# Decoder layer: conv, gated-MLP and pooling mixer, then squared-ReLU MLP

A Trainium2 kernel in raw Bass, and a series of changes to it. Each change is traced through the code, then its result is given.

The kernel runs four passes of 512 prompt tokens, and the last pass also carries 64 sample tokens as a fifth tile. Each pass consumes 88 weight slabs: the sync queue loads them into two `raw` buffers, the scalar engine and GpSimd split them into high and low parts in the four slots of `W`, and the tensor engine forms each product with them from three matmuls. The vector and scalar engines empty PSUM; the vector engine also runs the mixer stages in the order that `mixer_stages` gives, accumulates the MLP in `acc`, and applies the two layer norms together with the scalar engine. For every pass but the last, the final scaling of the output tiles in `xt` is done during the next pass's mixer, after which the sync queue stores them and reloads `xt` and `rows`. Explicit semaphores such as `lo_done`, `slab_used`, `fm_evac`, `e_stats`, `e_norm` and `y_ready` order all of this.

## The inputs

The reference program's inputs, by name, type and shape:

~~~text
x_prompt: float32 [1, 2048, 1024]
x_sample: float32 [8, 8, 1024]
c_prompt: float32 [1, 1024]
c_sample: float32 [8, 1024]
state_conv: float32 [1, 8, 2, 256]
state_pool: float32 [1, 8, 15, 256]
w_ada: float32 [1, 1024, 6144]
b_ada: float32 [1, 6144]
w_in: float32 [1, 1024, 2048]
conv_w: float32 [1, 3, 256]
sgu_g: float32 [1, 512]
sgu_b: float32 [1, 512]
w_s: float32 [1, 8, 128, 128]
b_s: float32 [1, 8, 128]
pool_w: float32 [1, 4, 64, 64]
pool_scale: float32 [1, 256]
w_out: float32 [1, 1024, 1024]
ln1_g: float32 [1, 1024]
ln1_b: float32 [1, 1024]
w_up: float32 [1, 1024, 4096]
w_down: float32 [1, 4096, 1024]
ln2_g: float32 [1, 1024]
ln2_b: float32 [1, 1024]
~~~

## The kernel

This version passes the check below. Parts that the changes do not touch are left out, as marked.

~~~python
from contextlib import ExitStack
import concourse.bass as bass
from concourse import mybir
F32 = mybir.dt.float32
F32R = mybir.dt.float32r
I32 = mybir.dt.int32
ACT = mybir.ActivationFunctionType
ALU = mybir.AluOpType
P = 128
D = 1024
KD = D // P
SEQ = 2048
GT = 512
SUPERS = SEQ // GT
NB, DT = 8, 8
ST = NB * DT
W_CONV, W_GMLP, W_POOL = 256, 512, 256
FF = 4 * D
HEADS = 8
HALF = D // 2
COL_B, COL_C, COL_X = 0, W_CONV, 2 * W_CONV
COL_U = 3 * W_CONV
COL_V = COL_U + W_GMLP
COL_P = COL_V + W_GMLP
CONV_BUF, POOL_BUF = 2, 15
WINDOWS = (2, 4, 8, 16)
ALPHA = 2.0 ** 0.25
EPS = 1e-5
RSQRT_MAGIC = float(0x5F3759DF)
SH1, SC1, G1, SH2, SC2, G2 = range(6)
SLOTS = 4
RAW = 2
N_SLABS = 88
SLAB_FM, SLAB_O, SLAB_UP0 = 4, 16, 24
N_FM = 12
MLP_GROUPS = 16
FM_PARTS = [("c", 0), ("x", 0), ("b", 0), ("pool", 0), ("u", 0), ("pool", 1), ("u", 1),
            ("c", 1), ("x", 1), ("b", 1), ("u", 2), ("u", 3)]
FM_COLS = [{"b": COL_B, "c": COL_C, "x": COL_X, "u": COL_U, "pool": COL_P}[part] + P * c
           for part, c in FM_PARTS]
O_PAIRS = [(0, 1), (2, 3), (6, 7), (4, 5)]
XN_ACT = (0, 1)
V_BANK = [4, 5, 6, 7, 3]
N_ADA = 24
ADA_COLS = 6 * D // N_ADA
ADA_FIRST = 2 * D // ADA_COLS
N_PRE = 3 + 2 + 2 + 2 + 1 + 2 + 1
DVE_STEPS = 176
def bcast(ap, n):
    return ap.partition_broadcast(n)
def o_bank(h, t):
    return (4 + 5 * h + t) % 8
def decoder_layer_kernel(nc, x_prompt, x_sample, c_prompt, c_sample, state_conv, state_pool,
# ... lines 54 to 58 left out
    with ctx:
        ctx.enter_context(nc.allow_non_contiguous_dma(reason="small tables turned by the DMA, once"))
        def sb(name, shape, dt=F32):
            return ctx.enter_context(nc.sbuf_tensor(name, shape, dt))
        def sem(name):
            return ctx.enter_context(nc.semaphore(name))
        W = sb("w_hilo", [P, SLOTS, 2, D], F32R)
        raw = sb("w_raw", [P, RAW, D])
        hT = sb("hT", [P, 2, KD, GT + ST], F32R)
        MH = sb("mixT_hidden", [P, 2, KD, GT + ST], F32R)
# ... lines 69 to 96 left out
        ps = ctx.enter_context(nc.psum_tensor("ps", [P, 8, 512], F32))
# ... lines 98 to 112 left out
        STATES = [(o_conv_p[0, 0], CONV_BUF, 0), (o_conv_s[0].rearrange("b r c -> (b r) c"), NB * CONV_BUF, 1),
# ... lines 114 to 172 left out
        y_ready = sem("y_ready")
        e_stats = sem("e_stats")
        e_norm = sem("e_norm")
        acc_gated = sem("acc_gated")
# ... lines 177 to 188 left out
        def rows_of(t):
            return P if t < 4 else ST
        def tokens(t):
            return slice(P * t, P * t + rows_of(t))
        def chunks(nt):
            return [(0, GT)] if nt == 4 else [(0, (GT + ST) // 2), ((GT + ST) // 2, GT + ST)]
        def fm_bank(f, nt, first=False):
            if nt == 5 or first:
                return 2 * (f % 2)
            return f % 4
        def fm_turns(nt, first):
            return 2 if nt == 5 or first else 4
        def fm_view(bank, nt):
            n = GT if nt == 4 else (GT + ST) // 2
            return ps[:, bank:bank + len(chunks(nt)), 0:n]
        def as_fm(ap, nt):
            return ap[:, 0:GT + (ST if nt == 5 else 0)].rearrange("p (c n) -> p c n", c=len(chunks(nt)))
        def pieces(bank, nt):
            if nt == 4:
                return [(ps[:, bank, 0:GT], 0)]
            n = (GT + ST) // 2
            return [(ps[:, bank, 0:n], 0), (ps[:, bank + 1, 0:GT - n], n),
                    (ps[:, bank + 1, GT - n:n], None)]
        def v_order(nt):
            return [0, 1, 2, 3] if nt == 4 else [4, 0, 1, 2, 3]
        def mixer_stages(nt, first, vector):
            F = [("F", n) for n in range(N_FM)]
            S01, S23 = ("S", [0, 1], 0 if nt == 4 else 1), ("S", [2, 3], 2 if nt == 4 else 3)
            if nt == 5:
                S4 = ("S", [4], 0)
                a = [S4, ("V", 1), F[0], ("V", 1)] if vector else [F[0], S4]
                a += [F[1], F[2]] if not vector else [F[1]]
                a += [S01, ("V", 2)] + ([F[2]] if vector else []) + [S23, F[3], F[4], N(0)]
            elif vector or first:
                a = [F[0], F[1], S01, ("V", 2), F[2], S23, F[3], F[4]]
            else:
                a = F[0:4] + [S01, F[4], S23]
            a += [F[5], F[6], N(1), F[7], ("M", 0), N(2), F[8], ("M", 1), N(3)] + F[9:]
            if first:
                out, u = [], ADA_FIRST
                for x in a:
                    out.append(x)
                    if x[0] == "F":
                        for _ in range(2 if x[1] < 4 else 1):
                            out.append(("A", u))
                            u += 1
                a = out + [("E", u - 1)]
            return [x for x in a if vector or x[0] not in "VN"]
        def N(t):
            return "N", t
        def ada_pieces_after(f):
            return [ADA_FIRST + 2 * f, ADA_FIRST + 2 * f + 1] if f < 4 else [ADA_FIRST + 4 + f]
        def ada_buffer(u):
            b = (u % 4) if u < ADA_FIRST else (u % 2)
            t = (xt if b < 2 else acc)[:, 2 * (b % 2):2 * (b % 2) + 2, :]
            return t.rearrange("p t (a n) -> p (t a) n", a=4)
        def ada_bias(u):
            return gs[0:1 + NB, ADA_COLS * (u % 4):ADA_COLS * (u % 4) + ADA_COLS]
        x0_tile = [acc[:, 4, :], rows[:, 1, :], rows[:, 0, :], rows[:, 2, :]]
        def down_bank(nt, parity, j):
            return 4 + (2 * nt * parity + j) % 4
# ... lines 250 to 255 left out
        def _(sp):
# ... lines 257 to 275 left out
            def x0_load(t):
                sp.dma_start(x0_tile[t], x_prompt[0, P * t:P * t + P, :]).then_inc(x0_loaded, 16)
# ... lines 278 to 294 left out
            for c in range(2):
                sp.dma_start(convw[:, c, :],
                             conv_w[0, :, P * c:P * c + P].rearrange("w p -> p w")).then_inc(s_pre, 16)
            sp.dma_start(pscale[:, :], pool_scale[0].rearrange("(c p) -> p c", p=P)).then_inc(s_pre, 16)
            sp.dma_start(lnT[:, 0, :], ln1_g[0].rearrange("(k p) -> p k", p=P)).then_inc(s_pre, 16)
            sp.dma_start(lnT[:, 1, :], ln1_b[0].rearrange("(k p) -> p k", p=P)).then_inc(s_pre, 16)
# ... lines 301 to 319 left out
            ada_piece(7)
            def slab(s, n, src, sizes, i=None, free=True):
                slot = (n if i is None else i) % RAW
                if free:
                    sp.wait_ge(lo_done, s * N_SLABS + n - RAW + 1)
# ... lines 325 to 328 left out
            def early_slab(s, n, free=True):
                if n < SLAB_FM:
                    slab(s, n, w_in_v[:, 2 * n:2 * n + 2, COL_V:COL_V + W_GMLP], 2, free=free)
                elif n < SLAB_O:
                    col = FM_COLS[n - SLAB_FM]
                    slab(s, n, w_in_v[:, :, col:col + P], KD)
                else:
                    h, k = (n - SLAB_O) // 4, O_PAIRS[(n - SLAB_O) % 4][0]
                    slab(s, n, w_out_v[:, k:k + 2, HALF * h:HALF * h + HALF], 2)
            def load_residual(s):
                for t in range(4):
                    sp.dma_start(xt[:, t, :], x_prompt[0, bass.ds(s * GT + P * t, P), :]
                                 ).then_inc(x_loaded[t], 16)
                sp.dma_start(rows[:, 0, :], bcast(mod_rows[0, G1 * D:G1 * D + D], P)).then_inc(rows_loaded, 16)
                sp.dma_start(rows[:, 1, :], bcast(ln1_g[0], P)).then_inc(rows_loaded, 16)
                sp.dma_start(rows[:, 2, :], bcast(ln1_b[0], P)).then_inc(rows_loaded, 16)
            def load_gs(which):
                for b in range(NB):
                    sp.dma_start(gs[DT * b:DT * b + DT, :],
                                 bcast(mod_rows[1 + b, which * D:which * D + D], DT)).then_inc(gs_loaded, 16)
            def store(s, t):
                sp.wait_ge(y_ready, 4 * s + t + 1)
                if t < 4:
                    dst = y_prompt[0, bass.ds(s * GT + P * t, P), :]
                else:
                    dst = y_sample.rearrange("b t d -> (b t) d")
                sp.dma_start(dst, xt[0:rows_of(t), t, :]).then_inc(y_stored, 16)
            def mixer_slab(s, n):
                early_slab(s, n)
                if 16 <= n < 20:
                    store(s - 1, n - 16)
                if n == 20:
                    sp.wait_ge(y_stored, 64 * s)
                    load_residual(s)
            def mlp_dma(s, nt, last):
                def up(g, f, i, n):
                    slab(s, n, w_up_v[:, :, bass.ds(f * P, P)], KD, i)
                def down(f, i, n):
                    slab(s, n, w_down_v[:, bass.ds(f, 1), :].rearrange("p a n -> p (a n)"), 0, i)
                def next_x(t):
                    if t:
                        sp.wait_ge(xt_tr, 4 * s + 4 + t)
                    sp.dma_start(gs[:, :], x_prompt[0, bass.ds(s * GT + GT + P * t, P), :]).then_inc(gs_x, 16)
                for i in range(2):
                    up(0, i, i, SLAB_UP0 + i)
                for i in range(2):
                    up(1, 2 + i, i, SLAB_UP0 + 2 + i)
                for i in range(2):
                    down(i, i, SLAB_UP0 + 4 + i)
                with sp.Fori(1, 4) as g:
                    for i in range(2):
                        up(g + 1, 2 * g + 2 + i, i, SLAB_UP0 + 2 + 4 * g + i)
                    for i in range(2):
                        down(2 * g + i, i, SLAB_UP0 + 4 + 4 * g + i)
                sp.wait_ge(x1_ready, s + 1)
                sp.dma_start(rows[:, 0, :], bcast(mod_rows[0, G2 * D:G2 * D + D], P)).then_inc(rows_loaded, 16)
                sp.dma_start(rows[:, 1, :], bcast(ln2_g[0], P)).then_inc(rows_loaded, 16)
                sp.dma_start(rows[:, 2, :], bcast(ln2_b[0], P)).then_inc(rows_loaded, 16)
                if last:
                    sp.wait_ge(st_rows, 8)
                    for dst, n, q in STATES:
                        sp.dma_start(dst, gs[0:n, 2 * P * q:2 * P * q + 2 * P]).then_inc(st_stored, 16)
                    sp.wait_ge(st_stored, 16 * len(STATES))
                    load_gs(G2)
                else:
                    next_x(0)
                with sp.Fori(4, 15) as g:
                    for i in range(2):
                        up(g + 1, 2 * g + 2 + i, i, SLAB_UP0 + 2 + 4 * g + i)
                    for i in range(2):
                        down(2 * g + i, i, SLAB_UP0 + 4 + 4 * g + i)
                for i in range(2):
                    down(30 + i, i, 86 + i)
                if not last:
                    for n in range(12):
                        if n in (0, 2, 4):
                            next_x(1 + n // 2)
                        early_slab(s + 1, n)
# ... lines 407 to 426 left out
            mlp_dma(0, 4, False)
            with sp.Fori(1, SUPERS - 1) as s:
                for n in range(12, 24):
                    mixer_slab(s, n)
                mlp_dma(s, 4, False)
            s = SUPERS - 1
            for n in range(12, 16):
                mixer_slab(s, n)
# ... lines 435 to 441 left out
            for t in range(5):
                store(s, t)
            sp.wait_ge(y_stored, 64 * SUPERS + 16)
        @block.gpsimd
        def _(pool):
            count = [0]
            def step(ins):
                count[0] += 1
                ins.then_inc(s_pool0, 1)
                pool.wait_ge(s_pool0, count[0])
            step(pool.memset(ident[:, :], 0.0))
            pool.affine_select(out=ident[:, :], in_=ident[:, :], compare_op=ALU.not_equal, fill=1.0,
                               base=0, pattern=[[-1, P]], channel_multiplier=1).then_inc(s_ident, 1)
            for m in (ln_now, ln_end):
                step(pool.memset(m[0][:, :, :], 1.0))
            pool.memset(raw[:, :, :], 0.0).then_inc(s_prep, 1)
            step(pool.memset(zcarry[:, :, :], 0.0))
            step(pool.memset(pcarry[:, :, :], 0.0))
            for g, w in enumerate(WINDOWS):
                q, c = 64 * (g % 2), g // 2
                step(pool.memset(invw[q:q + 64, c:c + 1], 1.0 / w))
                step(pool.memset(invtab[q:q + 64, c, :], 1.0 / w))
                for t in range(w - 1):
                    step(pool.memset(invtab[q:q + 64, c, t:t + 1], 1.0 / (t + 1)))
            pool.wait_ge(s_corner, 16 * (4 + NB))
            v = raw[0:ST, 0, 2 * P:2 * P + HEADS * ST].rearrange("p (h i) -> p h i", h=HEADS)
            step(pool.affine_select(out=v, in_=v, compare_op=ALU.is_ge, fill=0.0,
                                    base=0, pattern=[[0, HEADS], [1, ST]], channel_multiplier=-1))
            step(pool.tensor_copy(wsS[0:ST, 0, :, :], v))
            step(pool.tensor_tensor(wsS[0:ST, 1, :, :], v, wsS[0:ST, 0, :, :], ALU.subtract))
            v = raw[:, 0, 0:2 * P].rearrange("p (c n) -> p c n", c=2)
            step(pool.tensor_copy(pwT[:, 0, :, :], v))
            step(pool.tensor_tensor(pwT[:, 1, :, :], v, pwT[:, 0, :, :], ALU.subtract))
            v = raw[:, 1, :].rearrange("p (h i) -> p h i", h=HEADS)
            step(pool.affine_select(out=v, in_=v, compare_op=ALU.is_ge, fill=0.0,
                                    base=0, pattern=[[0, HEADS], [1, P]], channel_multiplier=-1))
            step(pool.tensor_copy(wsT[:, 0, :, :], v))
            pool.tensor_tensor(wsT[:, 1, :, :], v, wsT[:, 0, :, :], ALU.subtract).then_inc(s_prep, 1)
            with pool.Fori(0, SUPERS * N_SLABS // SLOTS) as i:
                for j in range(SLOTS):
                    pool.wait_ge(hi_done, SLOTS * i + j + 1)
                    pool.tensor_tensor(W[:, j, 1, :], raw[:, j % RAW, :], W[:, j, 0, :],
                                       ALU.subtract).then_inc(lo_done, 1)
            def gate_acc(t):
                pool.wait_ge(d_evac, 128 * (SUPERS - 1) + 15 * 10 + 2 * t + 2)
                a = acc[0:rows_of(t), t, :]
                pool.tensor_tensor(a, a, rows[:, 0, :] if t < 4 else gs[0:ST, :],
                                   ALU.mult).then_inc(acc_gated, 1)
            def gain(t):
                pool.wait_ge(e_norm, 3 * (SUPERS - 1) + t + 1)
                x = xt[0:rows_of(t), t, :]
                pool.tensor_tensor(x, x, rows[0:rows_of(t), 1, :], ALU.mult).then_inc(y_scaled, 1)
            pool.wait_ge(rows_loaded, 96 * SUPERS)
            pool.wait_ge(gs_loaded, 2 * 16 * NB)
            for t in range(3):
                gate_acc(t)
            gain(0)
            gate_acc(3)
            gain(1)
            gate_acc(4)
            for t in range(2, 5):
                gain(t)
        @block.scalar
        def _(act):
            act.wait_ge(s_cT, 1)
            act.activation(siluT[:, :], ps[:, 0, 0:KD * (1 + NB)], ACT.Silu).then_inc(s_silu, 1)
            def hi_part(s, n, slot=None, turn=None, free=True):
                slot = n % SLOTS if slot is None else slot
                turn = n // RAW if turn is None else turn
# ... lines 511 to 514 left out
            def x_affine(s, t, prologue=False):
                act.wait_ge(xt_tr, 4 * s + t + 1)
                for half in range(2):
                    if t:
                        act.wait_ge(x_split, 8 * s + 2 * t + half - 1)
                    elif not prologue:
                        act.wait_ge(hid_ready, 32 * s - 1 + half)
                    for q in range(4):
# ... lines 523 to 526 left out
                    ins.then_inc(x_tmp, 1)
            def relu2(s, f, i, n, nt, first=False):
                act.wait_ge(slab_used, s * N_SLABS + n + 1)
                if not first:
                    act.wait_ge(hid_ready, s * 32 + f - 1)
                h = as_fm(htmp[:, i, :], nt)
                act.activation(h, fm_view(2 * i, nt), ACT.Relu).then_inc(s_chain_act, 1)
                act.wait_ge(s_chain_act, s * 32 + f + 1)
                act.activation(h, h, ACT.Square).then_inc(relu_done, 1)
            def end_normal(t, count):
                act.wait_ge(e_stats, count)
                r = rows_of(t)
                act.activation(xt[0:r, t, :], xt[0:r, t, :], ACT.Identity, bias=ln_end[2][0:r, t:t + 1],
                               scale=ln_end[1][0:r, t:t + 1]).then_inc(e_norm, 1)
            def super_act(s, nt, first, last):
                def v_normal(t, count):
                    act.wait_ge(v_stats, count)
                    r = rows_of(t)
                    act.activation(ps[0:r, V_BANK[t], :], ps[0:r, V_BANK[t], :], ACT.Identity,
                                   bias=ln_now[2][0:r, t:t + 1], scale=ln_now[1][0:r, t:t + 1]
                                   ).then_inc(v_norm_act, 1)
                def o_normal(t):
                    act.wait_ge(o_stats, s + 1)
                    act.activation(xt[:, t, :], xt[:, t, :], ACT.Identity, bias=ln_now[2][:, t:t + 1],
                                   scale=ln_now[1][:, t:t + 1]).then_inc(xn_act, 1)
                for n in range(SLAB_UP0):
                    if n == 3 and nt == 5:
                        v_normal(4, s + 1)
                    if n == 4:
                        for t in range(4):
                            v_normal(t, s + nt - 3)
                        if not first:
                            for t in (1, 2, 3):
                                end_normal(t, s)
                    hi_part(s, n + SLOTS)
                o_normal(0)
                o_normal(1)
                if first:
                    act.wait_ge(s_mod2, 1)
                for k in range(KD):
                    act.wait_ge(o_tr, 8 * s + k + 1)
                    if k >= 2:
                        act.wait_ge(o_split, 8 * s + k - 1)
                    act.activation(htmp[:, k % 2, 0:GT], ps[:, 4 + 2 * (k % 2), :], ACT.Identity,
                                   bias=bias2[:, k, 0:1], scale=scale2[:, k, 0:1]).then_inc(o_tmp, 1)
                for i in range(2):
                    relu2(s, i, i, SLAB_UP0 + i, nt, first=True)
                    hi_part(s, SLAB_UP0 + SLOTS + i)
                for i in range(2):
                    relu2(s, 2 + i, i, SLAB_UP0 + 2 + i, nt)
                    hi_part(s, SLAB_UP0 + 2 + SLOTS + i)
                for i in range(2):
                    hi_part(s, SLAB_UP0 + 4 + SLOTS + i)
                def ups(g):
                    for i in range(2):
                        n = SLAB_UP0 + 2 + 4 * g + i
                        relu2(s, 2 * g + 2 + i, i, n, nt)
                        hi_part(s, n + SLOTS, slot=2 + i, turn=(SLAB_UP0 + 2 + SLOTS) // RAW + 2 * g)
                with act.Fori(1, 14) as g:
                    ups(g)
                    for i in range(2):
                        hi_part(s, SLAB_UP0 + 4 + 4 * g + i + SLOTS, slot=i,
                                turn=(SLAB_UP0 + 4 + SLOTS) // RAW + 2 * g)
                ups(14)
                if not last:
                    for half in range(2):
                        for t in (2 * half, 2 * half + 1):
                            x_affine(s + 1, t)
                        for i in range(2):
                            hi_part(s, N_SLABS + 2 * half + i)
            act.wait_ge(s_mod1, 1)
            for t in range(4):
                x_affine(0, t, prologue=True)
                hi_part(0, t, free=False)
            super_act(0, 4, True, False)
            with act.Fori(1, SUPERS - 1) as s:
                super_act(s, 4, False, False)
            super_act(SUPERS - 1, 5, False, True)
            for t in range(5):
                end_normal(t, SUPERS + t // 3)
        @block.tensor
        def _(pe):
            def mm3(out, w_hi, w_lo, x_hi, x_lo, start, stop):
                pe.matmul(out, w_hi, x_hi, start=start, stop=False)
                pe.matmul(out, w_hi, x_lo, start=False, stop=False)
                return pe.matmul(out, w_lo, x_hi, start=False, stop=stop)
            def ada_product(u):
                pe.wait_ge(ada_in[u % 4], 32 * (u // 4 + 1))
                if u >= 2:
                    pe.wait_ge(ada_T, u - 1)
                buf = ada_buffer(u)
                for k in range(KD):
                    ins = pe.matmul(ps[0:1 + NB, 1 + 2 * (u % 2), 0:ADA_COLS],
                                    siluT[:, (1 + NB) * k:(1 + NB) * (k + 1)], buf[:, k, :],
                                    start=(k == 0), stop=(k == KD - 1))
                ins.then_inc(ada_mm, 1)
            def ada_turn(u):
                pe.wait_ge(ada_row, u + 1)
# ... lines 625 to 677 left out
            def sgu_half(s, nt, t, pos, half):
# ... lines 679 to 687 left out
                ins.then_inc(sgu_done, 1)
            def super_pe(s, nt, first, last):
                for n in range(4):
                    pe.wait_ge(lo_done, s * N_SLABS + n + 1)
                    order = v_order(nt) if n else range(nt)
                    for pos, t in enumerate(order):
                        r = rows_of(t)
                        if n == 0:
                            pe.wait_ge(x_split, 8 * s + 2 * min(t, 3) + 2)
                            if first and t == 0:
                                pe.wait_ge(xs_split, 1)
                        if n == 0 and not first:
# ... lines 700 to 786 left out
                for t in range(nt):
                    if t in XN_ACT:
                        pe.wait_ge(xn_act, 2 * s + XN_ACT.index(t) + 1)
                    else:
                        pe.wait_ge(xn_dve, 2 * s + t - 1)
# ... lines 792 to 810 left out
                def up(g, slab0, slot0):
                    for i in range(2):
                        pe.wait_ge(relu_done, s * 32 + 2 * g + i - 1)
                        fm_product(s, slab0 + i, slot0 + i, 2 * i, nt)
                def down(g, parity, slab0, slot0, after=None):
                    pe.wait_ge(lo_done, s * N_SLABS + slab0 + 2)
                    pe.wait_ge(hid_ready, s * 32 + 2 * g + 2)
                    for t in range(nt):
                        r = rows_of(t)
                        for h in range(2):
                            j = 2 * t + h
                            if j >= 4 or not (isinstance(g, int) and g == 0):
                                pe.wait_ge(d_evac, s * 128 + g * (2 * nt) + j - 3)
                            end = j == 2 * nt - 1
                            for kk in range(2):
                                ins = mm3(ps[0:r, down_bank(nt, parity, j), :],
                                          MH[:, 0, 2 * parity + kk, tokens(t)],
                                          MH[:, 1, 2 * parity + kk, tokens(t)],
                                          W[:, slot0 + kk, 0, HALF * h:HALF * h + HALF],
                                          W[:, slot0 + kk, 1, HALF * h:HALF * h + HALF],
                                          kk == 0, kk == 1)
                                if end:
                                    ins.then_inc(slab_used, 1)
                            if not end:
                                ins.then_inc(d_done, 1)
                        if after:
                            after(t)
# ... lines 838 to 852 left out
                down(0, 0, SLAB_UP0 + 4, 0,
                     after=(lambda t: pe.wait_ge(st_rows, 8) if t == 0 else None) if last else None)
                with pe.Fori(0, 6) as j:
                    for par in (1, 0):
# ... lines 857 to 871 left out
        def _(dve):
# ... lines 873 to 878 left out
            def do(ins):
                step(ins)
                sync()
# ... lines 882 to 918 left out
            def normalise(out, x, t, ln):
                r = rows_of(t)
                return dve.tensor_scalar(out, x, ln[0][0:r, t, 0:1], ln[1][0:r, t:t + 1],
                                         ALU.subtract, ALU.mult)
            def scale_bias(a, b, ln, sem_, value):
                sync()
                rsqrt(a, b, ln)
                signal(dve.scalar_tensor_tensor(ln[2][:, a:b], ln[0][:, a:b, 0], -1.0, ln[1][:, a:b],
                                                ALU.mult, ALU.mult), sem_, value)
# ... lines 928 to 968 left out
            def sgu_half(s, t, half, count):
# ... lines 970 to 972 left out
                for odd in range(2):
# ... lines 974 to 983 left out
                    else:
                        step(dve.tensor_tensor(dst, src, bias, ALU.add))
            def copy_pieces(s, f, nt, bank, prompt, sample, other=None):
                ps_ = pieces(bank, nt)
                for n, (src, a) in enumerate(ps_):
# ... lines 989 to 1001 left out
            mix_order = [0, 2, 3, 6, 7, 1, 4, 5]
            def mix_out(s, nt, k, x):
                n = GT + (ST if nt == 5 else 0)
                signal(split(MH[:, 0, k, 0:n], MH[:, 1, k, 0:n], x),
                       mix_ready, 8 * s + mix_order.index(k) + 1)
            def wait_fm(s, f):
                dve.wait_ge(slab_used, s * N_SLABS + SLAB_FM + f + 1)
            def conv_fm(s, nt, f, bank):
                part, c = FM_PARTS[f]
                wait_fm(s, f)
                if part == "c":
                    dve.tensor_copy(as_fm(htmp[:, 0, :], nt), fm_view(bank, nt)).then_inc(fm_evac, 1)
                    dve.wait_ge(fm_evac, s * N_FM + f + 1)
                elif part == "x":
                    do(dve.tensor_copy(zp_[:, 0:CONV_BUF], zcarry[:, c, :]))
                    if nt == 5:
# ... lines 1018 to 1021 left out
                    dve.wait_ge(fm_evac, s * N_FM + f + 1)
                    seqs = [(bufA[:, 0:GT], lambda a: zp_[:, a:a + GT])]
                    if nt == 5:
                        seqs.append((bufA[:, GT:GT + ST].rearrange("p (b i) -> p b i", b=NB),
                                     lambda a: zs_[:, :, a:a + DT]))
                    for o, z in seqs:
                        do(dve.tensor_scalar(o, z(0), convw[:, c, 0:1], None, ALU.mult))
                        for a in (1, 2):
                            do(dve.scalar_tensor_tensor(o, z(a), convw[:, c, a:a + 1], o, ALU.mult, ALU.add))
                    step(dve.tensor_copy(zcarry[:, c, :], zp_[:, GT:GT + CONV_BUF]))
                    if nt == 5:
# ... lines 1033 to 1036 left out
                else:
                    dve.tensor_tensor(as_fm(bufB, nt), fm_view(bank, nt), as_fm(bufA, nt),
                                      ALU.mult).then_inc(fm_evac, 1)
                    dve.wait_ge(fm_evac, s * N_FM + f + 1)
                    mix_out(s, nt, c, bufB[:, 0:GT + (ST if nt == 5 else 0)])
            def pool_fm(s, nt, f, bank):
                c = FM_PARTS[f][1]
# ... lines 1044 to 1056 left out
                for z, cut, n, d, shape in seqs:
                    L = POOL_BUF + n
                    A, B = shape(bufA), shape(bufB)
# ... lines 1060 to 1064 left out
                    for q, S in ((slice(0, 64), A), (slice(64, P), B)):
                        step(dve.scalar_tensor_tensor(d[q], cut(S, POOL_BUF, L)[q], invw[q, c:c + 1],
                                                      cut(z, POOL_BUF, L)[q], ALU.mult, ALU.subtract))
                    sync()
                    if n == GT:
                        for q, S in ((slice(0, 64), A), (slice(64, P), B)):
                            step(dve.tensor_tensor(d[q, 0:16], S[q, POOL_BUF:POOL_BUF + 16],
                                                   invtab[q, c, :], ALU.mult))
                        sync()
                        do(dve.tensor_tensor(d[:, 0:16], d[:, 0:16], z[:, POOL_BUF:POOL_BUF + 16],
                                             ALU.subtract))
                do(dve.tensor_scalar(invtab[:, c, :], invtab[:, c, :], 0.0, invw[:, c:c + 1],
                                     ALU.mult, ALU.add))
                step(dve.tensor_copy(pcarry[:, c, :], pp_[:, GT:GT + POOL_BUF]))
                if nt == 5:
                    step(dve.tensor_copy(plast[:, c, 0:POOL_BUF], pp_[:, GT:GT + POOL_BUF]))
                    step(dve.tensor_copy(
                        plast[:, c, POOL_BUF:].rearrange("p (b n) -> p b n", b=NB), psm[:, :, DT:]))
                sync()
                n = GT + (ST if nt == 5 else 0)
                signal(split(rs[:, c, 0, 0:n], rs[:, c, 1, 0:n], htmp[:, 0, 0:n]), d_ready, 2 * s + c + 1)
            def pool_out(s, nt, c):
                dve.wait_ge(pm_done, 2 * s + c + 1)
                pv = fm_view(4 + 2 * c, nt)
                k = 6 + c
                do(dve.tensor_scalar(as_fm(bufB, nt), pv, pscale[:, c:c + 1], None, ALU.mult))
                mix_out(s, nt, k, bufB[:, 0:GT + (ST if nt == 5 else 0)])
            def u_fm(s, nt, f, bank):
                c = FM_PARTS[f][1]
                wait_fm(s, f)
                dve.tensor_tensor(as_fm(bufB, nt), fm_view(bank, nt), as_fm(sg[:, c, :], nt),
                                  ALU.mult).then_inc(fm_evac, 1)
                dve.wait_ge(fm_evac, s * N_FM + f + 1)
                mix_out(s, nt, 2 + c, bufB[:, 0:GT + (ST if nt == 5 else 0)])
            def gate_rows(t):
                return rows[:, 0, :] if t < 4 else gs[0:ST, :]
            def end_residual(t):
                r = rows_of(t)
                a, x = acc[0:r, t, :], xt[0:r, t, :]
                do(dve.tensor_tensor(a, a, gate_rows(t)[0:r, :], ALU.mult))
                do(dve.scalar_tensor_tensor(x, x, ALPHA, a, ALU.mult, ALU.add))
                for i in range(2):
                    sums(t, i, xt[0:r, t, HALF * i:HALF * i + HALF])
                mean_var(t, 2, ln_end)
            def end_sums(t):
                r = rows_of(t)
                x = xt[0:r, t, :]
                dve.wait_ge(acc_gated, t + 1)
                do(dve.scalar_tensor_tensor(x, x, ALPHA, acc[0:r, t, :], ALU.mult, ALU.add))
                for i in range(2):
                    sums(t, i, xt[0:r, t, HALF * i:HALF * i + HALF])
                mean_var(t, 2, ln_end)
            def end_norm(s, t):
                r = rows_of(t)
                x = xt[0:r, t, :]
                if t == 0:
                    do(normalise(x, x, t, ln_end))
                else:
                    dve.wait_ge(e_norm, 3 * s + t)
                do(dve.tensor_tensor(x, x, rows[0:r, 1, :], ALU.mult))
                signal(dve.tensor_tensor(x, x, rows[0:r, 2, :], ALU.add), y_ready, 4 * s + t + 1)
            def super_dve(s, nt, first, last):
                todo = list(enumerate(v_order(nt)))
                def some_v(n):
                    for _ in range(n):
                        if todo:
                            pos, t = todo.pop(0)
                            v_tile(s, nt, t, pos)
                if nt == 4 and not first:
                    end_norm(s - 1, 0)
                for pos, t in enumerate(v_order(nt)):
                    if pos < nt - 1:
                        dve.wait_ge(v_done, 3 * s + pos + 1)
                    else:
                        dve.wait_ge(slab_used, s * N_SLABS + 4)
                    sums(t, 0, ps[0:rows_of(t), V_BANK[t], :])
                    mean_var(t, 1, ln_now)
                    if t == 4:
                        scale_bias(4, 5, ln_now, v_stats, s + 1)
                if nt == 5:
                    some_v(1)
                scale_bias(0, 4, ln_now, v_stats, s + nt - 3)
                if nt == 4:
                    some_v(2)
                halves = 0
                for stage in mixer_stages(nt, first, True):
                    if stage[0] == "F":
                        f = stage[1]
                        work = {"u": u_fm, "pool": pool_fm}.get(FM_PARTS[f][0], conv_fm)
                        work(s, nt, f, fm_bank(f, nt, first))
                    elif stage[0] == "S":
                        for half in range(2):
                            for t in stage[1]:
                                halves += 1
                                sgu_half(s, t, half, halves)
                        sync()
                        dve.wait_ge(sgu_evac, 8 * s + halves)
                    elif stage[0] == "V":
                        some_v(stage[1])
                    elif stage[0] == "N":
                        if not first:
                            end_norm(s - 1, stage[1])
                    elif stage[0] == "A":
                        ada_add(stage[1])
                        if stage[1] > ADA_FIRST:
                            ada_turned(stage[1] - 1)
                    elif stage[0] == "E":
                        ada_turned(stage[1])
                        second_modulation()
# ... lines 1174 to 1176 left out
                for h in range(2):
                    cols = slice(HALF * h, HALF * h + HALF)
                    for t in range(nt):
# ... lines 1180 to 1189 left out
                        signal(dve.tensor_tensor(tmp, ps[0:r, o_bank(h, t), :], gate_rows(t)[0:r, cols],
                                                 ALU.mult), o_evac, 8 * s + nt * h + t + 1)
                        x = xt[0:r, t, cols]
                        do(dve.scalar_tensor_tensor(x, x, ALPHA, tmp, ALU.mult, ALU.add))
                        sums(t, h, x)
                        if h == 1:
                            mean_var(t, 2, ln_now)
                scale_bias(0, nt, ln_now, o_stats, s + 1)
                for t in range(2, nt):
                    x = xt[0:rows_of(t), t, :]
# ... lines 1200 to 1209 left out
                def first_x1(t):
                    r = rows_of(t)
                    x = xt[0:r, t, :]
                    do(dve.tensor_tensor(x, x, rows[0:r, 1, :], ALU.mult))
                    ins = dve.tensor_tensor(x, x, rows[0:r, 2, :], ALU.add)
                    if t == nt - 1:
                        signal(ins, x1_ready, s + 1)
                    else:
                        step(ins)
                def down(g, parity, start, last_slab, after=None):
                    for t in range(nt):
                        r = rows_of(t)
                        for h in range(2):
                            j = 2 * t + h
                            if j == 2 * nt - 1:
                                dve.wait_ge(slab_used, s * N_SLABS + last_slab + 1)
                            else:
                                dve.wait_ge(d_done, s * 112 + g * (2 * nt - 1) + j + 1)
                            a = acc[0:r, t, HALF * h:HALF * h + HALF]
                            src = ps[0:r, down_bank(nt, parity, j), :]
                            if start:
                                dve.tensor_copy(a, src).then_inc(d_evac, 1)
                            else:
                                dve.wait_ge(d_evac, s * 128 + (g - 1) * (2 * nt) + j + 1)
                                dve.tensor_tensor(a, a, src, ALU.add).then_inc(d_evac, 1)
                        if after:
                            after(t)
# ... lines 1237 to 1257 left out
                for g in (13, 14):
                    for i in range(2):
                        hidden(2 * g + 2 + i, i, (g + 1) % 2)
                    if g == 14 and not last:
                        down(g, 0, False, SLAB_UP0 + 5 + 4 * g,
                             lambda t: x_tile(s + 1, t // 2) if t % 2 else None)
                    else:
                        down(g, g % 2, False, SLAB_UP0 + 5 + 4 * g)
                if not last:
                    down(15, 1, False, 87, lambda t: x_tile(s + 1, 2 + t // 2) if t % 2 else None)
                    dve.wait_ge(rows_loaded, 96 * s + 96)
                    dve.wait_ge(d_evac, s * 128 + 16 * 2 * nt)
                    for t in range(nt):
                        end_residual(t)
                    scale_bias(0, nt, ln_end, e_stats, s + 1)
                else:
                    def finish(t):
                        if t >= 1:
                            end_sums(t - 1)
                        if t == 3:
                            scale_bias(0, 3, ln_end, e_stats, SUPERS)
                        if t == 4:
                            end_sums(4)
                            scale_bias(3, 5, ln_end, e_stats, SUPERS + 1)
                    down(15, 1, False, 87, finish)
                    for t in range(nt):
                        dve.wait_ge(y_scaled, t + 1)
                        x = xt[0:rows_of(t), t, :]
                        signal(dve.tensor_tensor(x, x, rows[0:rows_of(t), 2, :], ALU.add),
                               y_ready, 4 * s + t + 1)
            ada_add(0)
            for u in range(1, 4):
                ada_add(u)
                ada_turned(u - 1)
            dve.wait_ge(s_prepe, 1)
            do(dve.tensor_copy(zstate[:, :, :], ps[:, 5, 0:32].rearrange("p (c n) -> p c n", c=2)))
            do(dve.tensor_copy(pstate[:, :, :], ps[:, 5, 128:368].rearrange("p (c n) -> p c n", c=2)))
            dve.wait_ge(s_prep, 1)
            dve.tensor_copy(raw[:, 1, :].rearrange("p (b n) -> p b n", b=2), ps[:, 6:8, :]).then_inc(s_pret, 1)
            for u in range(4, ADA_FIRST):
                ada_add(u)
                ada_turned(u - 1)
            ada_turned(ADA_FIRST - 1)
            dve.wait_ge(ada_T, ADA_FIRST)
            sc1 = modT[:, SC1 * KD:SC1 * KD + KD, :]
            signal(dve.tensor_scalar(sc1, sc1, 1.0, None, ALU.add), s_mod1, 1)
            x_tile(0, 0)
            x_sample()
# ... lines 1306 to 1309 left out
            before = local[0]
            with dve.Fori(1, SUPERS - 1) as s:
                base[0], local[0] = before + (s - 1) * DVE_STEPS, 0
                super_dve(s, 4, False, False)
                assert local[0] == DVE_STEPS, local[0]
            base[0], local[0] = before + (SUPERS - 2) * DVE_STEPS, 0
            super_dve(SUPERS - 1, 5, False, True)
_INS = ["x_prompt", "x_sample", "c_prompt", "c_sample", "state_conv", "state_pool", "w_ada", "b_ada",
        "w_in", "conv_w", "sgu_g", "sgu_b", "w_s", "b_s", "pool_w", "pool_scale", "w_out", "ln1_g",
        "ln1_b", "w_up", "w_down", "ln2_g", "ln2_b"]
_OUTS = [(1, SEQ, D), (NB, DT, D), (1, 1, CONV_BUF, W_CONV), (1, 1, POOL_BUF, W_POOL),
         (1, NB, CONV_BUF, W_CONV), (1, NB, POOL_BUF, W_POOL), (1, NB, DT, W_GMLP)]
def kernel(**inputs):
# ... lines 1323 to 1327 left out
    for name in _INS:
        a = np.ascontiguousarray(inputs[name])
        arrays[f"in_{name}"] = a
        args.append(nc.dram_tensor(f"in_{name}", a.shape, mybir.dt.from_np(a.dtype), kind="ExternalInput").ap())
    for i, shape in enumerate(_OUTS):
        args.append(nc.dram_tensor(f"out_{i}", shape, F32, kind="ExternalOutput").ap())
    args.append(nc.dram_tensor("mod_rows", (1 + NB, 6 * D), F32).ap())
# ... lines 1335 to 1338 left out
~~~

## The check

Each version is built for the chip and then run in the instruction-level simulator with its race detector on. The run must end, and the outputs must be finite and agree with the reference within bounds. A version can fail by a data race (a PSUM bank conflict among them), a semaphore race, a deadlock, NaN or inf, wrong values, a read of memory that it has not written, or a refusal by the build. The simulator fills memory that was never written with NaN and refuses most reads of bytes that still belong to an earlier tile.

## Change 1, to the kernel above

~~~diff
--- before.py
+++ after.py
@@ -355,9 +355,9 @@
                 sp.dma_start(dst, xt[0:rows_of(t), t, :]).then_inc(y_stored, 16)
             def mixer_slab(s, n):
                 early_slab(s, n)
-                if 16 <= n < 20:
-                    store(s - 1, n - 16)
-                if n == 20:
+                if 14 <= n < 18:
+                    store(s - 1, n - 14)
+                if n == 18:
                     sp.wait_ge(y_stored, 64 * s)
                     load_residual(s)
             def mlp_dma(s, nt, last):
~~~

In mixer_slab the stores of the previous pass's four output tiles, and the load_residual that follows them, are issued two slabs earlier. Two things are to be checked: whether every y_ready count that store awaits at slabs 14 to 17 can be reached with only the slabs issued by then, and whether load_residual overwrites xt and rows only after their last readers have finished.

`slab` makes slab 14 wait for `lo_done` at s * 88 + 13, so slabs 0 to 12 of the pass are already split in `W` when `store(s - 1, 0)` begins to block the queue. The vector engine runs `end_norm` for tile 0 ahead of F[5], and for tiles 1, 2 and 3 behind F[6], F[7] and F[8]. F[8] is slab 12: `wait_fm` asks `slab_used` for s * 88 + 13. ("M", 0) and ("M", 1) stand ahead of F[9] in both engines' lists. The scalar engine's `end_normal` calls, whose `e_norm` tiles 1 to 3 await, stand ahead of its `hi_part` of slab 8. The counts 4 * s - 3 to 4 * s therefore need no slab beyond those issued.

`y_ready` is raised by the last instruction of `end_norm`, which reads `rows[0:r, 2, :]` and writes the tile of `xt`. `rows[:, 0, :]` was last read in `end_residual`, earlier on the same engine and closed by `do`. At slab 18 the queue awaits `y_stored` at 64 * s. Four stores of 16 in each of s passes add up to exactly that, so every store has landed. `load_residual` overwrites only finished buffers.

Verdict: it passes the check.

Result: the version passed the check.

## Change 2, on top of change 1

~~~diff
--- before.py
+++ after.py
@@ -1087,8 +1087,8 @@
                 dve.wait_ge(pm_done, 2 * s + c + 1)
                 pv = fm_view(4 + 2 * c, nt)
                 k = 6 + c
-                do(dve.tensor_scalar(as_fm(bufB, nt), pv, pscale[:, c:c + 1], None, ALU.mult))
-                mix_out(s, nt, k, bufB[:, 0:GT + (ST if nt == 5 else 0)])
+                do(dve.tensor_scalar(as_fm(bufA, nt), pv, pscale[:, c:c + 1], None, ALU.mult))
+                mix_out(s, nt, k, bufA[:, 0:GT + (ST if nt == 5 else 0)])
             def u_fm(s, nt, f, bank):
                 c = FM_PARTS[f][1]
                 wait_fm(s, f)
~~~

pool_out now writes its scaled product to bufA instead of bufB, and mix_out splits it from there. Two things are to be checked: whether bufA holds no value that a later stage still has to read whenever pool_out writes it, and whether the split in mix_out reads exactly the span of bufA that the tensor_scalar wrote, after that write has completed.

In `conv_fm` the part "x" leaves the convolution in `bufA`, and the part "b" reads it through `as_fm(bufA, nt)`. `FM_PARTS` puts ("x", 1) at F[8] and ("b", 1) at F[9]. The stage list reads `F[7], ("M", 0), N(2), F[8], ("M", 1), N(3)] + F[9:]`. `pool_out` for c = 0 falls between F[7] and F[8], where the first convolution was consumed at F[2] and the second is not yet made. `pool_out` for c = 1 falls between F[8] and F[9], and its `tensor_scalar` covers the convolution with the scaled pool product. F[9] then multiplies by the wrong operand.

`as_fm(bufA, nt)` spans 512 columns, or 576 when nt is 5, and the slice given to `mix_out` spans the same. `do` calls `sync()` after the write, so the split for k = 7 reads correct data.

All these accesses sit on the vector engine, and `do` waits for each of these writes to `bufA`, so nothing races. `mix_out` with k = 1 receives wrong numbers in all four passes, and they flow through the output projection into both y outputs. `zcarry` is copied from `zp_`, so the saved states stay right.

Verdict: it gives wrong values.

Result: the version gave wrong values.

~~~text
output 0 (1, 2048, 1024): relative error 3.692e-01 (under 2e-2 is asked for); farthest at (0, 1262, 102): -10.09916877746582 for -4.288533687591553
output 1 (8, 8, 1024): relative error 3.532e-01 (under 2e-2 is asked for); farthest at (0, 3, 477): 0.027980946004390717 for -4.6599016189575195
output 2 (1, 1, 2, 256): relative error 7.172e-07 (under 2e-2 is asked for); farthest at (0, 0, 1, 113): 0.6782621145248413 for 0.6782581210136414
output 3 (1, 1, 15, 256): relative error 5.222e-07 (under 2e-2 is asked for); farthest at (0, 0, 9, 122): 1.3862063884735107 for 1.3862104415893555
output 4 (1, 8, 2, 256): relative error 6.835e-07 (under 2e-2 is asked for); farthest at (0, 6, 1, 110): 4.120845317840576 for 4.120852947235107
[cut]
~~~

## Change 3, to the kernel above

~~~diff
--- before.py
+++ after.py
@@ -214,16 +214,14 @@
         def mixer_stages(nt, first, vector):
             F = [("F", n) for n in range(N_FM)]
             S01, S23 = ("S", [0, 1], 0 if nt == 4 else 1), ("S", [2, 3], 2 if nt == 4 else 3)
+            a = [F[0]] + ([("S", [4], 0), ("V", 1)] if nt == 5 else [])
+            if vector or nt == 5 or first:
+                a += [F[1], S01, ("V", 2), F[2], S23, F[3]]
+            else:
+                a += [F[1], F[2], F[3], S01, F[4], S23]
+            a += ([F[4]] if vector or nt == 5 or first else []) + [F[5], F[6], ("M", 0), N(1), F[7], ("M", 1), N(2), F[8], N(3)] + F[9:]
             if nt == 5:
-                S4 = ("S", [4], 0)
-                a = [S4, ("V", 1), F[0], ("V", 1)] if vector else [F[0], S4]
-                a += [F[1], F[2]] if not vector else [F[1]]
-                a += [S01, ("V", 2)] + ([F[2]] if vector else []) + [S23, F[3], F[4], N(0)]
-            elif vector or first:
-                a = [F[0], F[1], S01, ("V", 2), F[2], S23, F[3], F[4]]
-            else:
-                a = F[0:4] + [S01, F[4], S23]
-            a += [F[5], F[6], N(1), F[7], ("M", 0), N(2), F[8], ("M", 1), N(3)] + F[9:]
+                a.insert(a.index(F[5]), N(0))
             if first:
                 out, u = [], ADA_FIRST
                 for x in a:
@@ -603,7 +601,7 @@
                 super_act(s, 4, False, False)
             super_act(SUPERS - 1, 5, False, True)
             for t in range(5):
-                end_normal(t, SUPERS + t // 3)
+                end_normal(t, SUPERS + t // 2)
         @block.tensor
         def _(pe):
             def mm3(out, w_hi, w_lo, x_hi, x_lo, start, stop):
@@ -1087,8 +1085,8 @@
                 dve.wait_ge(pm_done, 2 * s + c + 1)
                 pv = fm_view(4 + 2 * c, nt)
                 k = 6 + c
-                do(dve.tensor_scalar(as_fm(bufB, nt), pv, pscale[:, c:c + 1], None, ALU.mult))
-                mix_out(s, nt, k, bufB[:, 0:GT + (ST if nt == 5 else 0)])
+                do(dve.tensor_scalar(as_fm(bufA, nt), pv, pscale[:, c:c + 1], None, ALU.mult))
+                mix_out(s, nt, k, bufA[:, 0:GT + (ST if nt == 5 else 0)])
             def u_fm(s, nt, f, bank):
                 c = FM_PARTS[f][1]
                 wait_fm(s, f)
@@ -1144,8 +1142,7 @@
                 if nt == 5:
                     some_v(1)
                 scale_bias(0, 4, ln_now, v_stats, s + nt - 3)
-                if nt == 4:
-                    some_v(2)
+                some_v(1 if nt == 5 else 2)
                 halves = 0
                 for stage in mixer_stages(nt, first, True):
                     if stage[0] == "F":
@@ -1274,11 +1271,11 @@
                     def finish(t):
                         if t >= 1:
                             end_sums(t - 1)
-                        if t == 3:
-                            scale_bias(0, 3, ln_end, e_stats, SUPERS)
+                        if t in (2, 4):
+                            scale_bias(t - 2, t, ln_end, e_stats, SUPERS - 1 + t // 2)
                         if t == 4:
                             end_sums(4)
-                            scale_bias(3, 5, ln_end, e_stats, SUPERS + 1)
+                            scale_bias(4, 5, ln_end, e_stats, SUPERS + 2)
                     down(15, 1, False, 87, finish)
                     for t in range(nt):
                         dve.wait_ge(y_scaled, t + 1)
~~~

The stage order in mixer_stages is rewritten, pool_out moves to bufA, and the final ln_end statistics are signalled and awaited in three groups. Two things are to be checked: whether the tensor and vector engines' stage lists let every wait on the other be met, and whether no convolution result in bufA is still to be read when either pool_out writes there.

For nt == 5 and for the first pass both engines get one list, from which the tensor engine drops only "V" and "N". With nt == 5 the two `some_v(1)` calls supply tiles 4 and 0, the first "V" tile 1 ahead of S01, and the second tiles 2 and 3 ahead of S23. In the other passes the tensor engine puts F[2] and F[3] before S01 and F[4] before S23. `fm_bank` returns F[4] to bank 0, which the vector engine empties at F[0]. `d_ready` is signalled in F[3] and F[5], before both "M" stages. No wait points at a stage placed behind it.

The convolution is in `bufA` from F[1] to F[2] and from F[8] to F[9]; `pool_fm` uses it as scratch inside F[3] and F[5]. The new list reads `F[6], ("M", 0), N(1), F[7], ("M", 1), N(2), F[8]`, and F[7] writes `htmp`. Both writes of `pool_out` find `bufA` free.

`scale_bias` signals 4, 5 and 6 for tiles 0-1, 2-3 and 4. `SUPERS + t // 2` awaits 4, 4, 5, 5, 6.

Verdict: it passes the check.

Result: the version passed the check.

## Change 4, on top of change 3

~~~diff
--- before.py
+++ after.py
@@ -353,9 +353,9 @@
                 sp.dma_start(dst, xt[0:rows_of(t), t, :]).then_inc(y_stored, 16)
             def mixer_slab(s, n):
                 early_slab(s, n)
-                if 16 <= n < 20:
-                    store(s - 1, n - 16)
-                if n == 20:
+                if 14 <= n < 18:
+                    store(s - 1, n - 14)
+                if n == 18:
                     sp.wait_ge(y_stored, 64 * s)
                     load_residual(s)
             def mlp_dma(s, nt, last):
~~~

The stores of the previous pass's four output tiles and the load_residual after them move two slabs earlier in mixer_slab. Two things are to be checked: whether load_residual refills xt and rows only once every end_norm and store that uses them is done, and whether each end_norm behind an awaited y_ready can run on the slabs that the queue has already issued.

`load_residual` at slab 18 stands behind `sp.wait_ge(y_stored, 64 * s)`. Each of the s earlier passes contributes four stores of 16, so this count equals everything issued. The Trainium skill ("DMA: Bandwidth & Descriptors") states that a transfer's data has landed only at its full 16, hence no store still reads `xt`. `store(s - 1, 3)` at slab 17 has also awaited `y_ready` at 4 * s, which the last instruction of the fourth `end_norm` raises after reading `rows[0:r, 2, :]`. `rows[:, 0, :]` was last read in `end_residual`, before any of them. The refill follows every use.

`end_norm` for tile 0 opens the pass, or precedes F[5] when nt is 5; tiles 1, 2 and 3 follow ("M", 0), ("M", 1) and F[8]. F[8] needs `slab_used` at s * 88 + 13, which is slab 12. Slab 14 was issued only after `lo_done` reached s * 88 + 13, so slab 12 is already split. The scalar engine's `end_normal` calls come before its `hi_part` of slab 8. Nothing awaited at slabs 14 to 17 needs a later slab.

Verdict: it passes the check.

Result: the version passed the check.

## Change 5, on top of change 4

~~~diff
--- before.py
+++ after.py
@@ -601,7 +601,7 @@
                 super_act(s, 4, False, False)
             super_act(SUPERS - 1, 5, False, True)
             for t in range(5):
-                end_normal(t, SUPERS + t // 2)
+                end_normal(t, SUPERS + t // 3)
         @block.tensor
         def _(pe):
             def mm3(out, w_hi, w_lo, x_hi, x_lo, start, stop):
~~~

The final loop of the scalar engine now has end_normal await e_stats at SUPERS + t // 3 instead of SUPERS + t // 2. Two things are to be checked: whether the count awaited for each tile is reached only after scale_bias has written that tile's columns of ln_end, and whether e_norm still rises in the tile order that gain counts on.

`finish` signals `e_stats` three times: 4 after `end_sums(1)` with columns 0 and 1 of `ln_end`, 5 after `end_sums(3)` with columns 2 and 3, and 6 with column 4. The loop now awaits 4 + t // 3, which is 4, 4, 4, 5, 5. Tile 2 asks for 4, but its columns come with 5.

After tile 1 the scalar engine finds 4 already reached and rewrites `xt[0:r, 2, :]` in place. The vector engine reaches `end_sums(2)` only in `finish(3)`, where `scalar_tensor_tensor` reads and writes the same tile. It awaits `acc_gated` at 3, raised by `gate_acc(2)` on GpSimd ahead of `gain(0)`, which says nothing of the scalar engine's final `end_normal` calls. The write and the read of `xt` are unordered: a data race. Tile 4 is a second fault, awaiting 5 for a column signalled with 6; it is met later, since `end_sums(4)` follows `end_sums(2)`.

`e_norm` stands at 9 after three passes of three and still rises through 10 to 14 in tile order, as `gain` counts. That order does not repair tile 2.

Verdict: it fails with a data race.

Result: the version failed with a data race.

~~~text
RaceCondition: Single-core race (core 0)
READ(xt) without proper synchronization with prior op WRITE(xt) which is Activation instruction #806, but this READ is only synchronized with Activation instructions through #803.
Prior Instruction I-2277 : ACT Activation wait:S[e_stats]>=4 out=[dt.float32@xt_set+2048:[[5120, 128], [1, 1024]]] in=[dt.float32@xt_set+2048:[[5120, 128], [1, 1024]], dt.float32@rtmp_end_set+2:[[5, 128], [1, 1]], dt.float32@rstd_end_set+2:[[5, 128], [1, 1]], 0] func=ActivationFunctionType.Identity  update:S[e_norm]++1
[cut]
~~~
